# Scratch column allocation for the state-space parameter arithmetic in `ssm_params`

A Trainium2 kernel in Tile, reviewed for correctness before it was run.

## The reference

~~~python
import math
import jax, jax.numpy as jnp
from jax import lax
import numpy as np
D_MODEL = 1024
BATCH = 1
SEQ = 1024
DEPTH = 1
D_FF = 2816
SSM_WIDTH = 512
SSM_GROUP = 16
SSM_GROUPS = SSM_WIDTH // SSM_GROUP
SSM_STATE = 64
DT_MIN = 1e-3
DT_MAX = 1e-1
ATT_HEADS = 8
ATT_HEAD_DIM = 64
ATT_WIDTH = ATT_HEADS * ATT_HEAD_DIM
GRID_W = 64
WIN_H = 8
WIN_W = 16
IN_COLS = SSM_WIDTH + 3 * ATT_WIDTH + 2 * D_MODEL
SPLITS = (SSM_WIDTH,
          SSM_WIDTH + ATT_WIDTH,
          SSM_WIDTH + 2 * ATT_WIDTH,
          SSM_WIDTH + 3 * ATT_WIDTH,
          SSM_WIDTH + 3 * ATT_WIDTH + D_MODEL)
EPS = 1e-6
NEG_INF = -1e30
kernel_name = "hybrid_s5_natten_macaron_encoder"
def rms_norm(x, gain):
    xf = x.astype(jnp.float32)
    inv = lax.rsqrt(jnp.mean(xf * xf, axis=-1, keepdims=True) + EPS)
    return (xf * inv * gain.astype(jnp.float32)).astype(x.dtype)
def swiglu(x, w_gate, w_up, w_down):
    return (jax.nn.silu(x @ w_gate) * (x @ w_up)) @ w_down
def _complex_scan_combine(left, right):
    a1r, a1i, b1r, b1i = left
    a2r, a2i, b2r, b2i = right
    return (a1r * a2r - a1i * a2i,
            a1r * a2i + a1i * a2r,
            a2r * b1r - a2i * b1i + b2r,
            a2r * b1i + a2i * b1r + b2i)
def s5_direction(u, a_re, a_im, log_dt, b_re, b_im, c_re, c_im, reverse):
    f32 = jnp.float32
    dt = jnp.exp(log_dt.astype(f32))[:, None]
    lam_re = a_re.astype(f32)
    lam_im = a_im.astype(f32)
    zr, zi = lam_re * dt, lam_im * dt
    mag = jnp.exp(zr)
    lb_re, lb_im = mag * jnp.cos(zi), mag * jnp.sin(zi)
    den = lam_re * lam_re + lam_im * lam_im
    nr, ni = lb_re - 1.0, lb_im
    f_re = (nr * lam_re + ni * lam_im) / den
    f_im = (ni * lam_re - nr * lam_im) / den
    br, bi = b_re.astype(f32), b_im.astype(f32)
    bb_re = f_re[..., None] * br - f_im[..., None] * bi
    bb_im = f_re[..., None] * bi + f_im[..., None] * br
    uf = u.astype(f32)
    bu_re = jnp.einsum('blgc,gpc->blgp', uf, bb_re)
    bu_im = jnp.einsum('blgc,gpc->blgp', uf, bb_im)
    seq_len = u.shape[1]
    a_shape = (1, seq_len) + lb_re.shape
    a_seq_re = jnp.broadcast_to(lb_re, a_shape)
    a_seq_im = jnp.broadcast_to(lb_im, a_shape)
    _, _, s_re, s_im = lax.associative_scan(
        _complex_scan_combine, (a_seq_re, a_seq_im, bu_re, bu_im),
        reverse=reverse, axis=1)
    return (jnp.einsum('blgp,gcp->blgc', s_re, c_re.astype(f32))
            - jnp.einsum('blgp,gcp->blgc', s_im, c_im.astype(f32)))
def neighbourhood_attention_2d(q, k, v, rpb):
    bsz, seq_len, _ = q.shape
    rows = seq_len // GRID_W
    kh = min(WIN_H, rows)
    grid = (bsz, rows, GRID_W, ATT_HEADS, ATT_HEAD_DIM)
    qg = q.reshape(grid) * (ATT_HEAD_DIM ** -0.5)
    kg = k.reshape(grid)
    vg = v.reshape(grid)
    r = jnp.arange(rows)
    row_start = jnp.clip(r - kh // 2, 0, rows - kh)
    row_idx = row_start[:, None] + jnp.arange(kh)[None, :]
    k_band = kg[:, row_idx]
    v_band = vg[:, row_idx]
    col = jnp.arange(GRID_W)
    col_start = jnp.clip(col - WIN_W // 2, 0, GRID_W - WIN_W)
    col_mask = ((col[None, :] >= col_start[:, None])
                & (col[None, :] < col_start[:, None] + WIN_W))
    scores = jnp.einsum('brqhd,brkchd->bhrqkc', qg, k_band).astype(jnp.float32)
    dr = row_idx - r[:, None] + (WIN_H - 1)
    dc = jnp.clip(col[None, :] - col[:, None], -(WIN_W - 1), WIN_W - 1) + (WIN_W - 1)
    bias = rpb.astype(jnp.float32)[:, dr[:, None, :, None], dc[None, :, None, :]]
    scores = jnp.where(col_mask[:, None, :], scores + bias[None], NEG_INF)
    probs = jax.nn.softmax(scores, axis=(-2, -1)).astype(v.dtype)
    out = jnp.einsum('bhrqkc,brkchd->brqhd', probs, v_band)
    return out.reshape(bsz, seq_len, ATT_WIDTH)
def setup_inputs(seed: int = 0) -> dict:
    key = jax.random.key(seed)
    ks = iter(jax.random.split(key, 40))
    f32 = jnp.float32
    def nrm(shape, scale):
        return jax.random.normal(next(ks), shape, f32) * scale
    def gain(shape):
        return 1.0 + nrm(shape, 0.01)
    L_ = DEPTH
    G, P, C = SSM_GROUPS, SSM_STATE, SSM_GROUP
    a_im_init = jnp.broadcast_to(jnp.pi * jnp.arange(P, dtype=f32), (L_, G, P))
    def log_dt():
        return jax.random.uniform(next(ks), (L_, G), f32,
                                  minval=math.log(DT_MIN), maxval=math.log(DT_MAX))
    inp = {}
    inp["x"] = nrm((BATCH, SEQ, D_MODEL), 1.0)
    inp["ffn1_norm"] = gain((L_, D_MODEL))
    inp["ffn1_w_gate"] = nrm((L_, D_MODEL, D_FF), D_MODEL ** -0.5)
    inp["ffn1_w_up"] = nrm((L_, D_MODEL, D_FF), D_MODEL ** -0.5)
    inp["ffn1_w_down"] = nrm((L_, D_FF, D_MODEL), D_FF ** -0.5)
    inp["mix_norm"] = gain((L_, D_MODEL))
    inp["w_in"] = nrm((L_, D_MODEL, IN_COLS), D_MODEL ** -0.5)
    inp["ssm_a_re_fwd"] = -0.5 + nrm((L_, G, P), 0.01)
    inp["ssm_a_im_fwd"] = a_im_init + nrm((L_, G, P), 0.01)
    inp["ssm_log_dt_fwd"] = log_dt()
    inp["ssm_b_re_fwd"] = nrm((L_, G, P, C), (2.0 * C) ** -0.5)
    inp["ssm_b_im_fwd"] = nrm((L_, G, P, C), (2.0 * C) ** -0.5)
    inp["ssm_c_re_fwd"] = nrm((L_, G, C, P), P ** -0.5)
    inp["ssm_c_im_fwd"] = nrm((L_, G, C, P), P ** -0.5)
    inp["ssm_a_re_bwd"] = -0.5 + nrm((L_, G, P), 0.01)
    inp["ssm_a_im_bwd"] = a_im_init + nrm((L_, G, P), 0.01)
    inp["ssm_log_dt_bwd"] = log_dt()
    inp["ssm_b_re_bwd"] = nrm((L_, G, P, C), (2.0 * C) ** -0.5)
    inp["ssm_b_im_bwd"] = nrm((L_, G, P, C), (2.0 * C) ** -0.5)
    inp["ssm_c_re_bwd"] = nrm((L_, G, C, P), P ** -0.5)
    inp["ssm_c_im_bwd"] = nrm((L_, G, C, P), P ** -0.5)
    inp["ssm_d"] = nrm((L_, SSM_WIDTH), 1.0)
    inp["ssm_w_glu"] = nrm((L_, SSM_WIDTH, SSM_WIDTH), SSM_WIDTH ** -0.5)
    inp["ssm_b_glu"] = nrm((L_, SSM_WIDTH), 0.02)
    inp["att_rpb"] = nrm((L_, ATT_HEADS, 2 * WIN_H - 1, 2 * WIN_W - 1), 0.02)
    inp["w_branch_ssm"] = nrm((L_, SSM_WIDTH, D_MODEL), SSM_WIDTH ** -0.5)
    inp["w_branch_att"] = nrm((L_, ATT_WIDTH, D_MODEL), ATT_WIDTH ** -0.5)
    inp["w_out"] = nrm((L_, D_MODEL, D_MODEL), D_MODEL ** -0.5)
    inp["ffn2_norm"] = gain((L_, D_MODEL))
    inp["ffn2_w_gate"] = nrm((L_, D_MODEL, D_FF), D_MODEL ** -0.5)
    inp["ffn2_w_up"] = nrm((L_, D_MODEL, D_FF), D_MODEL ** -0.5)
    inp["ffn2_w_down"] = nrm((L_, D_FF, D_MODEL), D_FF ** -0.5)
    inp["final_norm"] = gain((D_MODEL,))
    return inp
def reference(x, ffn1_norm, ffn1_w_gate, ffn1_w_up, ffn1_w_down, mix_norm, w_in,
              ssm_a_re_fwd, ssm_a_im_fwd, ssm_log_dt_fwd, ssm_b_re_fwd, ssm_b_im_fwd,
              ssm_c_re_fwd, ssm_c_im_fwd,
              ssm_a_re_bwd, ssm_a_im_bwd, ssm_log_dt_bwd, ssm_b_re_bwd, ssm_b_im_bwd,
              ssm_c_re_bwd, ssm_c_im_bwd,
              ssm_d, ssm_w_glu, ssm_b_glu, att_rpb, w_branch_ssm, w_branch_att, w_out,
              ffn2_norm, ffn2_w_gate, ffn2_w_up, ffn2_w_down, final_norm):
    bsz, seq_len, _ = x.shape
    h = x
    for layer in range(DEPTH):
        h = h + 0.5 * swiglu(rms_norm(h, ffn1_norm[layer]), ffn1_w_gate[layer],
                             ffn1_w_up[layer], ffn1_w_down[layer])
        u = rms_norm(h, mix_norm[layer])
        z = u @ w_in[layer]
        z_ssm, z_q, z_k, z_v, g_ssm, g_att = jnp.split(z, SPLITS, axis=-1)
        us = z_ssm.reshape(bsz, seq_len, SSM_GROUPS, SSM_GROUP)
        y_fwd = s5_direction(us, ssm_a_re_fwd[layer], ssm_a_im_fwd[layer], ssm_log_dt_fwd[layer],
                             ssm_b_re_fwd[layer], ssm_b_im_fwd[layer],
                             ssm_c_re_fwd[layer], ssm_c_im_fwd[layer], False)
        y_bwd = s5_direction(us, ssm_a_re_bwd[layer], ssm_a_im_bwd[layer], ssm_log_dt_bwd[layer],
                             ssm_b_re_bwd[layer], ssm_b_im_bwd[layer],
                             ssm_c_re_bwd[layer], ssm_c_im_bwd[layer], True)
        y_s = (y_fwd + y_bwd).reshape(bsz, seq_len, SSM_WIDTH) \
            + ssm_d[layer].astype(jnp.float32) * z_ssm.astype(jnp.float32)
        y_s = jax.nn.gelu(y_s.astype(x.dtype))
        y_s = y_s * jax.nn.sigmoid(y_s @ ssm_w_glu[layer] + ssm_b_glu[layer])
        branch_ssm = y_s @ w_branch_ssm[layer]
        y_a = neighbourhood_attention_2d(z_q, z_k, z_v, att_rpb[layer])
        branch_att = y_a @ w_branch_att[layer]
        merged = jax.nn.sigmoid(g_ssm) * branch_ssm + jax.nn.sigmoid(g_att) * branch_att
        h = h + merged @ w_out[layer]
        h = h + 0.5 * swiglu(rms_norm(h, ffn2_norm[layer]), ffn2_w_gate[layer],
                             ffn2_w_up[layer], ffn2_w_down[layer])
    return rms_norm(h, final_norm)
_drawn_inputs = setup_inputs
def setup_inputs(seed=0):
    import zlib
    import numpy as np
    out = dict(_drawn_inputs(seed))
    spreads = {}
    factors = {'ffn1_norm': 8.0,
     'mix_norm': 8.0,
     'ssm_a_re_fwd': 64.0,
     'ssm_a_im_fwd': 28.152,
     'ssm_log_dt_fwd': 200.0,
     'ssm_b_re_fwd': 39.984,
     'ssm_b_im_fwd': 38.752,
     'ssm_c_re_fwd': 40.184,
     'ssm_c_im_fwd': 39.256,
     'ssm_a_re_bwd': 64.0,
     'ssm_a_im_bwd': 26.84,
     'ssm_log_dt_bwd': 200.0,
     'ssm_b_re_bwd': 200.0,
     'ssm_b_im_bwd': 38.128,
     'ssm_c_re_bwd': 38.312,
     'ssm_c_im_bwd': 37.912,
     'ssm_b_glu': 64.0,
     'att_rpb': 64.0,
     'ffn2_norm': 170.943,
     'final_norm': 165.41}
    for name, (base, spread) in spreads.items():
        noise = np.random.default_rng([zlib.crc32(name.encode()), seed]).standard_normal(out[name].shape)
        drawn = base * np.exp(spread * noise) if base else spread * noise
        out[name] = __import__('jax').numpy.asarray(drawn.astype(out[name].dtype))
    for name, factor in factors.items():
        out[name] = (out[name] * factor).astype(out[name].dtype)
    return out
~~~

## The kernel before

This version produced NaN or inf:

~~~text
NonfiniteError: sp_3636 has 4096 nonfinite elements, 100%
~~~

Parts that the change does not touch are left out, as marked.

~~~python
import itertools
import math
import concourse.bass as bass
import concourse.tile as tile
from concourse import mybir
F32 = mybir.dt.float32
F32R = mybir.dt.float32r
I32 = mybir.dt.int32
AF = mybir.ActivationFunctionType
ALU = mybir.AluOpType
PSUM = bass.MemoryType.PSUM
DRAM = bass.MemoryType.DRAM
P = 128
KD = 8
NT = 1024
HALF = 512
NF = 22
EPS = 1e-6
BIG = 1e30
G1, GM, G2, GF, DS, BG = 0, 8, 16, 24, 32, 36
NVEC = 40
WHOLE = slice(0, HALF)
NG = 32
NB = 16
RL = 240
PACE, LEAD = 7, 48
GELU = (12, 8)
FILL = (36, 6, 6)
FETCH, RATE, GLU, LATE = 16, (0, 4, 4, 2), 23, 29
def hs(half):
    return slice(half * HALF, half * HALF + HALF)
RAWS, PARTS = 4, 8
FILLED, ACT, TAIL = 7, 26, 3
NP = NF // 2
FIRST = (1, 2, 6, 7, 5, 4, 3)
THEN = (1, 6, 2, 7, 5, 4, 3)
class Weights:
# ... lines 38 to 49 left out
    def plan_pairs(self, pairs, order, later=None):
        for p, q in order:
            if p not in self.pairs:
                self.pairs[p] = {"raw": len(self.raws)}
                self.raws.extend(pairs[p])
# ... lines 55 to 67 left out
    def load(self, upto):
        while self.loaded < min(upto, len(self.raws)) and self.live < RAWS:
            src = self.raws[self.loaded]
            n = src.shape[1]
            raw = self.pool.tile([P, 1024], F32, tag="wr", name="wr", bufs=RAWS)
# ... lines 73 to 79 left out
    def blocks(self, p):
# ... lines 81 to 87 left out
        s3, s2, s4 = (self.spool.tile([P, HALF], F32, tag="ws4", name="ws", bufs=6) for _ in range(3))
# ... lines 89 to 92 left out
    def step(self, n=1):
        for _ in range(min(n, len(self.steps))):
            self.steps.pop(0)()
    def prepare_one(self):
        nc, u = self.nc, self.units[self.split]
        if u[0] == "u":
# ... lines 99 to 102 left out
            hi, lo = (self.pool.tile([P, 1024], F32R, tag="wp", name="wp", bufs=PARTS) for _ in (0, 1))
# ... lines 104 to 111 left out
        else:
# ... lines 113 to 123 left out
            t = self.pool.tile([P, 1024], F32R, tag="wp", name="wp", bufs=PARTS)
# ... lines 125 to 130 left out
            else:
                for i, left in st["left"].items():
                    if q in left:
                        left.remove(q)
                        if not left:
                            self.drop(st["raw"] + i)
        if self.split in self.jobs:
            self.job(*self.jobs.pop(self.split))
        self.split += 1
        self.load(len(self.raws))
# ... lines 141 to 155 left out
    def next(self, ahead=2):
        if ahead is not None:
            self.prepare(self.at + 1 + ahead)
        got = self.parts.pop(self.at)
        self.at += 1
        return got
class Body:
# ... lines 163 to 166 left out
    def bank(self, name="ps"):
        return self.psum.tile([P, HALF], F32, tag="ps", name=name, bufs=8)
    def pair(self, dt, name, pool=None, tag="b"):
        pool = pool or self.big
        return [pool.tile([P, HALF], dt, tag=tag, name=f"{name}{i}") for i in (0, 1)]
    def square_add(self, st, h, eng=None, sl=WHOLE):
        nc, n = self.nc, h.shape[1]
        if "acc" not in st:
            st["acc"] = self.const.tile([P, HALF], F32, tag="acc", name="acc", bufs=2)
            nc.scalar.activation(out=st["acc"][:, sl], in_=h, func=AF.Square)
        else:
            sq = self.const.tile([P, HALF], F32, tag="sq", name="sq", bufs=2)
# ... lines 179 to 189 left out
    def rstd(self, st, half, then=None, n=HALF, keep=True, at=0):
# ... lines 191 to 194 left out
        new = lambda x: self.const.tile([P, 8], F32, tag=x, name=x, bufs=2)
        y = self.rt[half] = new("rt")
        self.rsqrt(y[:, : 2 * m], ps[:, : 2 * m], new("rtt")[:, : 2 * m], new("rtm")[:, : 2 * m])
        diag = self.const.tile([P, HALF], F32, tag="sq", name="diag", bufs=2)
# ... lines 199 to 203 left out
        def spread():
            ps = self.bank()
            self.mm(ps[:, :n], self.ones, diag[:, :n])
            if keep:
                self.rs[half] = self.const.tile([P, HALF], F32, tag="rs", name="rs", bufs=2)
# ... lines 209 to 212 left out
    def enter(self, h, k, half, gcol, u, pool, tag):
        nc = self.nc
        n = ACT if tag == "act" else None
        hi = pool.tile([P, HALF], F32R, tag=tag, name="uh", bufs=n)
        lo = pool.tile([P, HALF], F32R, tag=tag, name="ul", bufs=n)
# ... lines 218 to 250 left out
    def passes(self, banks, w, cols, xh, xl, ks, halves=(0, 1), first=True, last=True):
        wh, wl = w
        n = len(ks)
        for part, xs in ((wh, (xh, xl)), (wl, (xh,))):
            for i, k in enumerate(ks):
                for j, x in enumerate(xs):
                    for half in halves:
                        st = first and part is wh and i == 0 and j == 0
                        sp = last and part is wl and i == n - 1
                        self.mm(banks[half], part[:, cols(i)], x[k][half], st, sp)
                        yield
    def run(self, gen):
# ... lines 263 to 291 left out
    def combine(self, x, gcol=None):
# ... lines 293 to 300 left out
        small = lambda: self.tmp.tile([P, HALF], F32, tag="act", name="tf", bufs=ACT)
        def part(q, j, src, big):
            T.setdefault(q, ([], []))
            pool, tag, n = (self.big, "b", None) if j < big else (self.tmp, "act", ACT)
            hi, lo = (pool.tile([P, HALF], F32R, tag=tag, name="tq", bufs=n) for _ in (0, 1))
# ... lines 306 to 318 left out
        def pre(j):
            gh, d = (self.big.tile([P, HALF], F32, tag="b", name="tf") for _ in (0, 1))
# ... lines 321 to 371 left out
    def work(self, n=1):
        for _ in range(min(n, len(self.todo))):
            self.todo.pop(0)()
    def gate_up_plain(self, f, uh, ul, after):
        W = self.W
# ... lines 377 to 387 left out
    def evac_plain(self, f, gate, up, half):
        nc = self.nc
        sg, a = (self.tmp.tile([P, HALF], F32, tag="act", name=n, bufs=ACT) for n in ("sg", "a"))
# ... lines 391 to 398 left out
    def gate_up(self, plain, after):
# ... lines 400 to 402 left out
        st = {f: {} for f in fs}
        bank_of = {1: "a", 2: "a", 6: "b", 7: "b", 4: "b", 5: "c", 3: "c"}
        add = lambda o, u, v: nc.vector.tensor_tensor(out=o, in0=u, in1=v, op=ALU.add)
        new = lambda n: self.tmp.tile([P, HALF], F32, tag="act", name=n, bufs=ACT)
        for n, (f, q) in enumerate(order):
            s = st[f]
            wh, wl = W.next(None)
            first = q in (1, 6, 5)
            if first:
                s[bank_of[q]] = self.bank()
            ps = s[bank_of[q]]
            xh, xl = self.T[q]
            go_on = not first
            for j in range(4):
                c = slice(j * P, j * P + P)
                self.mm(ps, wh[:, c], xh[j], first and j == 0, False, go_on)
                self.mm(ps, wh[:, c], xl[j], False, False, go_on)
            for j in range(4):
                c = slice(j * P, j * P + P)
                self.mm(ps, wl[:, c], xh[j], False, j == 3, go_on)
            if q == 1:
                s["t"] = new("t")
                nc.scalar.copy(s["t"], ps)
            elif q == 6:
                s["u"] = new("u")
                add(s["u"], s["t"], ps)
            elif q == 7:
                s["v"] = new("v")
                add(s["v"], s["t"], ps)
            elif q == 5:
                add(s["v"], s["v"], ps)
                nc.scalar.activation(out=s["v"], in_=s["v"], func=AF.Silu, scale=-1.0)
            elif q == 4:
                add(s["t"], s["t"], ps)
                nc.scalar.activation(out=s["t"], in_=s["t"], func=AF.Silu, scale=-1.0)
            elif q == 3:
                add(s["u"], s["u"], ps)
                nc.vector.tensor_tensor(out=s["u"], in0=s["u"], in1=s["v"], op=ALU.mult)
                nc.vector.tensor_tensor(out=s["t"], in0=s["t"], in1=s["a"], op=ALU.mult)
                self.activated(f, s["t"], s["u"], s["v"])
                st[f] = None
            W.fill(FILLED)
            after(n)
            if n > 3:
                self.work()
    def feed(self, steps, plain, others={}):
        rest = {2: ("T3",), 4: ("t1",), 5: ("T1", "t4"), 7: ("T4",), 9: ("B22",)}
        last = 7 * (NF - plain) - 1
        def after(n):
            self.poke()
            for x in rest.get(n, ()):
                steps[x]()
            if n in others:
                others[n]()
            if n == last - 5:
                for i in range(2):
                    self.down_load(i)
            if n == last - 1:
                self.down_split(0)
        self.early = ({}, {})
        self.gate_up(plain, after)
    def down_load(self, n):
        raw, parts = self.early
        if n < 7 * NP and n not in raw and n not in parts:
            raw[n] = self.tmp.tile([P, HALF], F32, tag="act", name="ar", bufs=ACT)
            self.nc.sync.dma_start(out=raw[n], in_=self.tq[THEN[n // NP] - 1, n % NP])
    def down_split(self, n):
        raw, parts = self.early
        if n < 7 * NP and n not in parts:
            hi, lo = (self.tmp.tile([P, HALF], F32R, tag="act", name="ap", bufs=ACT) for _ in (0, 1))
            self.split(hi, lo, raw.pop(n))
            parts[n] = (hi, lo)
    def feed_down(self, h, src, done, spans, side=iter(())):
        nc, W = self.nc, self.W
        parts = self.early[1]
        loads = [(k, half) for ks, half in ((range(4), 1), (range(4, KD), 0), (range(4, KD), 1), (range(4), 0)) for k in ks]
        def load():
            if loads:
                k, half = loads.pop(0)
                nc.sync.dma_start(out=h[k][half], in_=src[k][:, hs(half)])
        blocks = {
            1: (((0, 1), (1, 0), (1, 1)), False), 6: (((0, 1),), False), 2: (((0, 0),), True),
            7: (((1, 1),), False), 5: (((1, 1),), True), 4: (((1, 0),), True),
        }
        banks, todo = {}, self.todo
        def product(w, x, i, bank, sl, first, last, go_on):
            (wh, wl), (xh, xl) = w, x
            c = slice(i * P, i * P + P)
            o = bank[:, sl]
            self.mm(o, wh[:, c], xh[:, sl], first, False, go_on)
            self.mm(o, wh[:, c], xl[:, sl], False, False, go_on)
            self.mm(o, wl[:, c], xh[:, sl], False, last, go_on)
        def add(i, row, half, bank, ends, sl=WHOLE):
            t, c = h[4 * row + i][half][:, sl], (0.5, -0.5)[row]
            nc.vector.scalar_tensor_tensor(out=t, in0=bank[:, sl], scalar=c, in1=t, op0=ALU.mult, op1=ALU.add)
            if ends:
                done(4 * row + i, half, sl)
        work = self.work
        at = 0
        for q in THEN:
            first = q in (1, 6, 5)
            key = {1: 0, 2: 0, 6: 1, 7: 1, 4: 1, 5: 0, 3: 0}[q]
            if first:
                banks[key] = [self.bank() for _ in range(4)]
            mine = banks[key]
            for p in range(NP - TAIL * (q == 3)):
                for n in range(at + 1, at + 5):
                    self.down_load(n)
                w = W.next(3)
                x = parts.pop(at)
                for i in range(4):
                    product(w, x, i, mine[i], WHOLE, first and p == 0, p == NP - 1, not first)
                for n in (at + 1, at + 2):
                    self.down_split(n)
                load()
                work(2 if q == 6 or p < 2 else 1)
                self.poke()
                next(side, None)
                at += 1
            if q != 3:
                work(NF)
                into, ends = blocks[q]
                for row, half in into:
                    for i in range(4):
                        todo.append(lambda i=i, row=row, half=half, mine=mine, ends=ends: add(i, row, half, mine[i], ends))
        last = range(at, at + TAIL)
        units = [W.next(1 if n == at + TAIL - 1 else 2) for n in last]
        for n in last:
            self.down_load(n)
        for n in last:
            self.down_split(n)
        ended = []
        for j, sl in enumerate(spans):
            for i in range(4):
                for n in last:
                    product(units[n - at], parts[n], i, mine[i], sl, False, n == last[-1], True)
                while ended:
                    add(*ended.pop(0))
                ended.append((i, 0, 1, mine[i], True, sl))
                work()
                self.poke()
        while ended:
            add(*ended.pop(0))
        work(NF)
    def ssm_params(self):
        nc = self.nc
        tile = lambda name: self.big.tile([P, HALF], F32, tag="b", name=name)
        view = lambda t, o, *n: t[:, o : o + math.prod(n)].rearrange(
            "p (a b) -> p a b" if len(n) == 2 else "p (a b c) -> p a b c", **dict(zip("abc", n))
        )
        scratch, scratch4, kept, sines = (tile(n) for n in ("sp", "sc", "kept", "sines"))
        powers = [tile("lpow"), tile("lpow")]
        L = [view(t, 0, 9, NG) for t in powers]
        raw = view(powers[0], 9 * NG, 3, NG)
        nc.sync.dma_start(out=raw, in_=self.a["ssm_p"])
        are, aim, ldt = raw[:, 0, :], raw[:, 1, :], raw[:, 2, :]
        count = [0]
        def new():
            o = count[0] % 16 * NG
            count[0] += 1
            return scratch[:, o : o + NG]
        def tt(x, y, op, out=None):
            out = new() if out is None else out
            nc.vector.tensor_tensor(out=out, in0=x, in1=y, op=op)
            return out
        def ts(x, s1, op0, s2=None, op1=None, out=None):
            out = new() if out is None else out
            if op1 is None:
                nc.vector.tensor_scalar(out=out, in0=x, scalar1=s1, scalar2=None, op0=op0)
            else:
                nc.vector.tensor_scalar(out=out, in0=x, scalar1=s1, scalar2=s2, op0=op0, op1=op1)
            return out
        def stt(x, s, y, op0, op1, out=None):
            out = new() if out is None else out
            nc.vector.scalar_tensor_tensor(out=out, in0=x, scalar=s, in1=y, op0=op0, op1=op1)
            return out
        MAGIC = 12582912.0
        def nearest(x, scale):
            n = ts(x, scale, ALU.mult, MAGIC, ALU.add)
            return ts(n, MAGIC, ALU.subtract, out=n)
        def exp(x):
            x = ts(x, -104.0, ALU.max, 89.0, ALU.min)
            n = nearest(x, 1.44269504088896341)
            yield
            r = stt(n, -0.693359375, x, ALU.mult, ALU.add)
            stt(n, 2.12194440e-4, r, ALU.mult, ALU.add, out=r)
            t = ts(r, 1.9875691500e-4, ALU.mult)
            for c in (1.3981999507e-3, 8.3334519073e-3, 4.1665795894e-2, 1.6666665459e-1):
                stt(t, c, r, ALU.add, ALU.mult, out=t)
                yield
            z = tt(r, r, ALU.mult)
            stt(t, 5.0000001201e-1, z, ALU.add, ALU.mult, out=t)
            tt(t, r, ALU.add, out=t)
            ts(t, 1.0, ALU.add, 2.0, ALU.mult, out=t)
            ts(n, 126.0, ALU.add, 0.0, ALU.max, out=n)
            yield
            e = new()
            nc.vector.tensor_scalar(out=e.bitcast(I32), in0=n, scalar1=8388608.0, scalar2=None, op0=ALU.mult)
            return tt(t, e, ALU.mult, out=t)
        def sincos(x):
            n = nearest(x, 2.0 / math.pi)
            yield
            r = stt(n, -1.5703125, x, ALU.mult, ALU.add)
            stt(n, -4.837512969970703125e-4, r, ALU.mult, ALU.add, out=r)
            stt(n, -7.54978995489188216e-8, r, ALU.mult, ALU.add, out=r)
            yield
            ts(r, -0.8, ALU.max, 0.8, ALU.min, out=r)
            q = nearest(n, 0.25)
            stt(q, -4.0, n, ALU.mult, ALU.add, out=q)
            yield
            z = tt(r, r, ALU.mult)
            s = ts(z, -1.9515295891e-4, ALU.mult, 8.3321608736e-3, ALU.add)
            tt(s, z, ALU.mult, out=s)
            yield
            stt(s, -1.6666654611e-1, z, ALU.add, ALU.mult, out=s)
            tt(s, r, ALU.mult, out=s)
            tt(s, r, ALU.add, out=s)
            yield
            c = ts(z, 2.443315711809948e-5, ALU.mult, -1.388731625493765e-3, ALU.add)
            tt(c, z, ALU.mult, out=c)
            yield
            stt(c, 4.166664568298827e-2, z, ALU.add, ALU.mult, out=c)
            tt(c, z, ALU.mult, out=c)
            stt(z, -0.5, c, ALU.mult, ALU.add, out=c)
            ts(c, 1.0, ALU.add, out=c)
            yield
            ea = ts(q, 0.0, ALU.is_equal)
            eb = ts(q, 1.0, ALU.is_equal)
            ec = ts(q, -1.0, ALU.is_equal)
            yield
            tt(eb, ec, ALU.subtract, out=eb)
            tt(q, q, ALU.mult, out=q)
            ts(q, 4.0, ALU.is_equal, out=q)
            tt(ea, q, ALU.subtract, out=ea)
            yield
            sn = tt(s, ea, ALU.mult)
            t = tt(c, eb, ALU.mult)
            tt(sn, t, ALU.add, out=sn)
            yield
            tt(c, ea, ALU.mult, out=c)
            tt(s, eb, ALU.mult, out=s)
            tt(c, s, ALU.subtract, out=c)
            return sn, c
        dt = yield from exp(ldt)
        zr, zi = tt(are, dt, ALU.mult), tt(aim, dt, ALU.mult)
        mag = yield from exp(zr)
        yield
        sn, cs = yield from sincos(zi)
        yield
        def cmul(o, x, y, n):
            t, u = (view(scratch4, o, 4, NG)[:, :n] for o in (0, 4 * NG))
            tt(x[0], y[0], ALU.mult, out=t)
            tt(x[1], y[1], ALU.mult, out=u)
            tt(t, u, ALU.subtract, out=o[0])
            yield
            tt(x[0], y[1], ALU.mult, out=t)
            tt(x[1], y[0], ALU.mult, out=u)
            tt(t, u, ALU.add, out=o[1])
        def lam(k, n=1):
            return (L[0][:, k : k + n, :], L[1][:, k : k + n, :])
        def wide(k, n):
            return tuple(x.to_broadcast([P, n, NG]) for x in lam(k))
        nc.vector.memset(L[0][:, 0, :], 1.0)
        nc.vector.memset(L[1][:, 0, :], 0.0)
        tt(mag, cs, ALU.mult, out=L[0][:, 1, :])
        tt(mag, sn, ALU.mult, out=L[1][:, 1, :])
        yield from cmul(lam(2), lam(1), lam(1), 1)
        yield from cmul(lam(3, 2), lam(1, 2), wide(2, 2), 2)
        yield from cmul(lam(5, 4), lam(1, 4), wide(4, 4), 4)
        self.PW, self.PO = (
            [tile(n).rearrange("p (b c g s) -> p b c g s", b=NB, c=2, g=2) for _ in (0, 1)] for n in ("pw", "po")
        )
        for c in (0, 1):
            for i in (0, 1):
                for o, x, y in (
                    (self.PW[c], L[c][0:64, 0:8, :], L[c][64:128, 7::-1, :]),
                    (self.PO[c], L[c][0:64, 1:9, :], L[c][64:128, 8:0:-1, :]),
                ):
                    for half, z in ((slice(0, 64), x), (slice(64, 128), y)):
                        nc.scalar.copy(o[half, :, i], z.rearrange("p s (b g) -> p b g s", g=2))
                        yield
        den = tt(are, are, ALU.mult)
        t = tt(aim, aim, ALU.mult)
        tt(den, t, ALU.add, out=den)
        nc.vector.reciprocal(t, den)
        nr, ni = ts(L[0][:, 1, :], 1.0, ALU.subtract), L[1][:, 1, :]
        self.f = view(kept, 0, 2, NG)
        u, v = tt(nr, are, ALU.mult), tt(ni, aim, ALU.mult)
        yield
        tt(u, v, ALU.add, out=u)
        tt(u, t, ALU.mult, out=self.f[:, 0, :])
        yield
        tt(ni, are, ALU.mult, out=u)
        tt(nr, aim, ALU.mult, out=v)
        tt(u, v, ALU.subtract, out=u)
        tt(u, t, ALU.mult, out=self.f[:, 1, :])
        yield
        self.rho = kept[:, 2 * NG : 3 * NG]
        tt(mag, mag, ALU.mult, out=mag)
        tt(mag, mag, ALU.mult, out=mag)
        tt(mag, mag, ALU.mult, out=self.rho)
        self.cosines = view(kept, 3 * NG, 7, NG)
        self.sines = view(sines, 0, 7, 2, NG)
        for i in range(9):
            t, u = tt(cs, cs, ALU.mult), tt(sn, sn, ALU.mult)
            v = tt(cs, sn, ALU.mult)
            yield
            if i > 1:
                cs, sn = self.cosines[:, i - 2], self.sines[:, i - 2, 1]
            tt(t, u, ALU.subtract, out=cs)
            ts(v, 2.0, ALU.mult, out=sn)
            if i > 1:
                nc.scalar.activation(out=self.sines[:, i - 2, 0], in_=sn, func=AF.Copy, scale=-1.0)
            yield
    def ssm_quad(self, q):
        nc, pool = self.nc, self.ssm
        gs = slice(8 * q, 8 * q + 8)
        bc = pool.tile([P, 8, 64], F32, name="bc", bufs=1)
        nc.sync.dma_start(out=bc, in_=self.a["ssm_bc"][:, gs, :])
        yield
        bs, cs = (pool.tile([P, 4, 3, 2, 16], F32, tag=n, name=n, bufs=2) for n in ("bs", "cs"))
        pad = pool.tile([P, 4, 2, 2, 2, 16], F32, name="pad", bufs=2)
        t = pool.tile([P, 4, 2, 16], F32, tag="bt", name="bt", bufs=1)
# ... lines 726 to 740 left out
        flat = pool.tile([P, 2, 4, 32], F32, tag="sy", name="flat", bufs=1)
# ... lines 742 to 748 left out
        o = pool.tile([P, P], F32, tag="bt", name="k0o", bufs=1)
# ... lines 750 to 756 left out
    def ssm_wide(self, b):
# ... lines 758 to 762 left out
        place = lambda n, m: pool.tile([P, 2, 2, 8, 16], F32, tag=n, name=n, bufs=m)
        st["le"] = place("le", 2)
        st["lo"] = place("lo", 6)
        for o, w, x, y in ((st["le"], self.PW, bb, bi), (st["lo"], self.PO, cc, ci)):
            t = pool.tile([P, 2, 2, 8, 16], F32, tag="ta", name="lt", bufs=1)
# ... lines 768 to 775 left out
    def ssm_table(self, b):
        nc, pool, st = self.nc, self.ssm, self.ss[b]
        m = lambda o, x, y, op: nc.vector.tensor_tensor(out=o, in0=x, in1=y, op=op)
        if b % 4 == 0:
            tab = self.tab = pool.tile([P, 2, 8, P], F32, tag="tab", name="tab", bufs=1)
# ... lines 781 to 783 left out
            for i in range(7):
# ... lines 785 to 787 left out
                y = pool.tile([P, 2, 8, 64], F32, tag="ty", name="ty", bufs=1)[:, :, :, 0:n]
                m(new, old, self.cosines[:, i, gs].unsqueeze(1).unsqueeze(3).to_broadcast(sh), ALU.mult)
                m(y, old[:, ::-1], self.sines[:, i, :, gs].unsqueeze(3).to_broadcast(sh), ALU.mult)
                m(new, new, y, ALU.add)
        st["tab"] = (self.tab, slice(2 * (b % 4), 2 * (b % 4) + 2))
    def ssm_operands(self, b):
# ... lines 794 to 799 left out
        let = pool.tile([P, 2, 2, P], F32, tag="let", name="let", bufs=2)
# ... lines 801 to 812 left out
        o = pool.tile([32, 2, P], F32, tag="ko", name="ko", bufs=1)
# ... lines 814 to 817 left out
    def ssm_loads(self, b):
        nc, pool, st = self.nc, self.ssm, self.ss[b]
        st["m"] = pool.tile([P, 2, P], F32, tag="mm", name="sm", bufs=3)
        st["u"] = pool.tile([P, 2, P], F32, tag="su", name="su", bufs=3)
# ... lines 822 to 827 left out
    def ssm_enter(self, b):
# ... lines 829 to 833 left out
        e = pool.tile([P, 2, 2, P], F32, tag="ev", name="ev", bufs=1)
# ... lines 835 to 837 left out
    def rotate(self, x, st):
# ... lines 839 to 842 left out
        ta = pool.tile([P, 2, 2 * P], F32, tag="ta", name="ta", bufs=1)
        tb = pool.tile([P, 2, 2 * P], F32, tag="tb", name="tb", bufs=1)
# ... lines 845 to 848 left out
    def ssm_scan(self, b):
# ... lines 850 to 852 left out
        w = pool.tile([P, 2, 2, P], F32, tag="ev", name="ww", bufs=1)
# ... lines 854 to 874 left out
    def ssm_leave(self, b):
        nc, pool, st = self.nc, self.ssm, self.ss.pop(b)
        ps = self.bank()[:, 0 : 2 * P]
        for g in (0, 1):
# ... lines 879 to 882 left out
        y = pool.tile([P, 2, P], F32, tag="sy", name="sy", bufs=1)
# ... lines 884 to 887 left out
    def ssm_steps(self):
        self.sx = self.ssm.tile([P, 2, 2, P], F32, name="sx", bufs=1)
# ... lines 890 to 940 left out
    def ssm_inputs(self, u):
# ... lines 942 to 945 left out
        def leave(c, banks):
            z = self.ssm.tile([P, NT], F32, tag="z", name="z", bufs=1)
# ... lines 948 to 960 left out
        for c in range(4):
# ... lines 962 to 969 left out
            if c:
                while self.later:
                    self.poke()
                while waiting:
                    leave(*waiting.pop(0))
    def gates(self, u):
        nc, W = self.nc, self.W
        for c in range(16):
# ... lines 978 to 980 left out
            for half in (0, 1):
                g = self.big.tile([P, HALF], F32, tag="b", name="g")
                nc.scalar.copy(g, banks[half])
                nc.scalar.dma_start(out=self.gs[c, :, hs(half)], in_=g)
    def values(self, u, V):
        nc, W = self.nc, self.W
        for half in (0, 1):
# ... lines 988 to 1000 left out
            for t in range(4):
                v = self.big.tile([P, HALF], F32, tag="b", name="V")
                nc.scalar.activation(out=v, in_=banks[t], func=AF.Copy, scale=self.rt[half][:, 2 * t : 2 * t + 1])
                V.append(v)
    def heads(self, u):
        nc, W = self.nc, self.W
        box = {}
        def queries_keys(hp, own, stage):
            got = []
            for which in (0, 1):
# ... lines 1011 to 1020 left out
                new = lambda: place[0].tile([P, HALF], F32R, tag=place[1], name="qk", bufs=place[2])
                hi, lo = ([new(), new()] for _ in (0, 1))
                scale = 1.0 if which else -0.125
                for half in (0, 1):
                    t = stage.tile([P, HALF], F32, tag="st", name="qt", bufs=4)
# ... lines 1026 to 1033 left out
    def attend(self, V, queries_keys, box, y, s, at):
        nc, pool = self.nc, self.mix
        bm = self.bm
        def fill(n):
            for _ in range(n):
                if next(filler, "end") == "end" and not jobs and not loaded:
                    next(ahead, None)
        def window(c):
# ... lines 1042 to 1055 left out
        def soften(h, c, ps):
# ... lines 1057 to 1060 left out
            s = pool.tile([P, 384], F32, tag="s", name="s", bufs=6)
            sm = pool.tile([P, 4], F32, tag="sm", name="sm", bufs=6)
# ... lines 1063 to 1077 left out
        def turn(c, s):
# ... lines 1079 to 1083 left out
            pt = pool.tile([P, 384], F32, tag="pt", name="pt", bufs=4)
# ... lines 1085 to 1087 left out
        def values(hp, c, pt):
# ... lines 1089 to 1098 left out
            if c % 4 == 3 and hp < 3:
                t = pool.tile([P, HALF], F32, tag="yh", name="yh", bufs=2)
                nc.vector.tensor_copy(t, ps)
                nc.sync.dma_start(out=self.ya[hp, :, hs(half)], in_=t)
            elif c % 4 == 3:
                hi, lo = (self.big.tile([P, HALF], F32R, tag="b", name="at") for _ in (0, 1))
# ... lines 1105 to 1117 left out
        for n in range(end + 3):
# ... lines 1119 to 1135 left out
            if 0 <= n - 3 < end:
                values(*items[n - 3], stage.pop(n - 3))
            if n > FETCH:
                while loaded:
                    self.fetched(loaded.pop(0))
            for _ in range(RATE[min(max(n - FETCH, 0), len(RATE) - 1)]):
                if jobs and (len(jobs) > 6 or n > GLU + 4 and len(jobs) > 2 or n >= LATE):
                    loaded.append(self.fetch(jobs.pop(0), pool))
        self.run(ahead)
        self.run(ending)
    def bias(self, h):
        nc, pool = self.nc, self.pre
        raw = pool.tile([P, 384], F32, tag="raw", name="raw", bufs=1)
# ... lines 1149 to 1151 left out
        for i in (0, 1):
            if h // 2 % 2:
                t = self.const.tile([P, HALF], F32, tag=("acc", "sq")[h % 2], name="bm", bufs=2)[:, :384]
            else:
                t = pool.tile([P, 384], F32, tag="bm", name="bm", bufs=4)
            nc.gpsimd.tensor_tensor(out=t, in0=self.mask[:, i, :], in1=raw[:, ::-1], op=ALU.subtract)
            self.bm[h].append(t)
    def ssm_outputs(self, i):
        nc = self.nc
        y = self.tmp.tile([P, NT], F32, tag="y", name="y", bufs=2)
        nc.sync.dma_start(out=y, in_=self.ys[i * P : i * P + P])
        return y
    def gelu(self):
# ... lines 1165 to 1169 left out
        for n in range(9):
            i, j = n // 2, n % 2
            if n < 8:
                if j == 0:
                    if i < 3:
                        ys[i + 1] = self.ssm_outputs(i + 1)
                    fs[i] = [self.tmp.tile([P, HALF], F32, tag="yf", name="yf", bufs=4) for _ in (0, 1)]
                yj = ys[i][:, hs(j)]
                q = qs[n] = self.tmp.tile([P, HALF], F32, tag="gq", name="gq", bufs=2)
# ... lines 1179 to 1181 left out
            if n:
                i, j = (n - 1) // 2, (n - 1) % 2
                q, yj = qs.pop(n - 1), ys[i][:, hs(j)]
                nc.scalar.activation(out=q, in_=q, func=AF.Tanh, scale=math.sqrt(2.0 / math.pi))
                for half in (0, 1):
# ... lines 1187 to 1196 left out
    def glu(self, y, held):
        nc, W = self.nc, self.W
        for d in range(4):
# ... lines 1200 to 1202 left out
            for half in (0, 1):
                g = self.big.tile([P, HALF], F32, tag="b", name="gy")
# ... lines 1205 to 1208 left out
        for d, half, _ in held:
            t = self.big.tile([P, HALF], F32, tag="b", name="gt")
# ... lines 1211 to 1213 left out
    def glu_end(self, y, held, s):
# ... lines 1215 to 1225 left out
        for i, (d, half, g) in enumerate(held):
            sigmoid(i + 2)
            times(i + 1)
            hi, lo = (self.big.tile([P, HALF], F32R, tag="b", name="sp") for _ in (0, 1))
# ... lines 1230 to 1232 left out
    def fetch(self, job, pool):
        t = pool.tile([P, HALF], F32, tag="st", name="ft", bufs=4)
        self.nc.sync.dma_start(out=t, in_=job[1][job[2], :, hs(job[3])])
        return job, t
    def fetched(self, got):
        (out, _, i, half, scale), t = got
        nc = self.nc
        hi, lo = (self.big.tile([P, HALF], F32R, tag="b", name="fp") for _ in (0, 1))
# ... lines 1241 to 1245 left out
    def merge_ahead(self, a):
        W = self.W
# ... lines 1248 to 1254 left out
    def merge(self, s, a):
        nc, W = self.nc, self.W
        mh, ml, g, bs, ended = [], [], {}, {}, []
        def load():
            if loads:
                d, half = loads.pop(0)
                ready.append((d, half))
                for i in (0, 1):
                    t = self.tmp.tile([P, HALF], F32, tag="act", name="gl", bufs=ACT) if d else self.big.tile(
# ... lines 1264 to 1284 left out
        for _ in range(4):
            scaled(ready[0])
            sigmoid(ready.pop(0))
        ahead, ba = self.ahead
        for d in (0, 1):
# ... lines 1290 to 1292 left out
        for d in range(KD):
            w = ahead.pop(0) if ahead else W.next()
            pool, tag, n = (self.big, "b", None) if d < 4 else (self.tmp, "act", ACT)
            hi, lo = ([pool.tile([P, HALF], F32R, tag=tag, name="m", bufs=n) for _ in (0, 1)] for _ in (0, 1))
            for half in (0, 1):
                x, y = g.pop((d, 0, half)), g.pop((d, 1, half))
                ps = bs.pop((d, half)) if d < 2 else product(s, w, 0, half)
                nc.vector.tensor_tensor(out=x, in0=x, in1=ps, op=ALU.mult)
                ps = product(a, w, 4, half, (3,), ba.pop((d, half))) if d < 2 else product(a, w, 4, half)
                nc.vector.tensor_tensor(out=y, in0=y, in1=ps, op=ALU.mult)
                nc.gpsimd.tensor_tensor(out=x, in0=x, in1=y, op=ALU.add)
                while ended:
                    self.split(*ended.pop(0))
                ended.append((hi[half], lo[half], x))
                if d and ready:
                    scaled(ready[0])
                    sigmoid(ready.pop(0))
                if d and (d, half) > (1, 0):
                    load()
            mh.append(hi)
            ml.append(lo)
        self.split(*ended.pop(0))
        return mh, ml
    def project(self, m, h, done):
# ... lines 1317 to 1325 left out
    def build(self):
        nc, tc, a = self.nc, self.tc, self.a
        pool = lambda name, bufs=1, **kw: tc.tile_pool(name=name, bufs=bufs, **kw)
        with pool("const") as const, pool("w", 3) as wp, pool("big", 48) as big, pool("dram", space=DRAM) as dram, pool(
            "psum", 8, space=PSUM
        ) as psum, tc.manual_schedule():
# ... lines 1332 to 1334 left out
            scratch = lambda name, shape: dram.tile(shape, F32, name=name)
            self.zs = scratch("zs", [NB, P, 2, P])
            self.ys = scratch("ys", [4 * P, NT])
            self.rows = scratch("rows", [NG, 16, RL])
            self.k0s = scratch("k0s", [4, P, P])
            self.gs = scratch("gs", [16, P, NT])
            self.ya = scratch("ya", [4, P, NT])
            self.sd = scratch("sd", [4, P, NT])
            self.hd = scratch("hd", [KD, P, NT])
            self.tq = scratch("tq", [7, NP, P, HALF])
            self.sums = {i: scratch(f"sums{i}", [4, NP, P, HALF]) for i in (1, 2)}
            self.hm = scratch("hm", [KD, P, NT])
            self.plan_ffn(W, 1, a["wg1"], a["wu1"], a["wd1"], 3)
            self.plan_mix(W)
            self.plan_ffn(W, 2, a["wg2"], a["wu2"], a["wd2"], 0)
            h = [self.pair(F32, "h") for _ in range(KD)]
            self.vecs = const.tile([P, NVEC], F32, name="vecs")
# ... lines 1352 to 1358 left out
            self.ident = const.tile([P, P], F32, name="ident")
            nc.sync.dma_start(out=self.ident, in_=a["ident"])
            self.ones = const.tile([P, P], F32, name="ones")
            nc.vector.memset(self.ones, 1.0 / NT)
            self.eps = const.tile([P, 1], F32, name="eps")
            nc.vector.memset(self.eps, EPS)
            um = self.new_u()
            with pool("ffn1", 2) as self.tmp:
# ... lines 1367 to 1369 left out
                def square(k, half):
                    t = self.tmp.tile([P, HALF], F32, tag="act", name="sq", bufs=ACT)
# ... lines 1372 to 1391 left out
                def after1(n):
# ... lines 1393 to 1396 left out
                    if n == KD:
                        W.prepare(6)
                        self.evac_plain(*held.pop(0))
                        self.evac_plain(*held.pop(0))
                def after2(n):
                    if n == 4:
                        self.evac_plain(*held.pop(0))
                        self.evac_plain(*held.pop(0))
                    if n in more:
                        steps[more[n]]()
# ... lines 1407 to 1424 left out
                steps["T2"]()
                self.feed(steps, 3, {0: lambda: self.evac_plain(*held.pop(0)), 3: lambda: self.evac_plain(*held.pop(0))})
                h2 = [self.pair(F32, "h") for _ in range(KD)]
                mix_done = self.normed(h2, GM, um, ((big, "b"), (big, "b")))
# ... lines 1429 to 1434 left out
            with pool("ssm") as self.ssm:
                self.ss = {}
                g = self.ssm_steps()
                V = []
# ... lines 1439 to 1442 left out
                self.run(g)
                self.PW = self.PO = self.cosines = self.sines = self.rho = self.f = None
            yp, s, at = (([[None, None] for _ in range(4)], [[None, None] for _ in range(4)]) for _ in (0, 1, 2))
            with pool("pre") as self.pre:
                self.bm = {}
                self.mask = self.pre.tile([P, 2, 384], F32, name="mask")
# ... lines 1449 to 1462 left out
            with pool("ffn2", 2) as self.tmp:
# ... lines 1464 to 1512 left out
                def done2(d, half, sl):
# ... lines 1514 to 1516 left out
                    for i in range(len(spans)) if at is None else (at,):
                        if spans[i][0] == half:
                            ended[i] += 1
                            if i < last:
                                tt = h[d][half][:, spans[i][1]]
                                nc.scalar.activation(out=tt, in_=tt, func=AF.Copy, scale=self.vecs[:, GF + d : GF + d + 1])
                    if at is not None and ended[at] == KD:
                        then = lambda rs: finish(at, rs)
                        self.defer(
# ... lines 1526 to 1576 left out
def program(nc, arrays):
    a = {
        n: nc.dram_tensor(f"in_{n}", v.shape, mybir.dt.from_np(v.dtype), kind="ExternalInput").ap()
        for n, v in arrays.items()
    }
    out = nc.dram_tensor("out", (KD, P, NT), F32, kind="ExternalOutput").ap()
# ... lines 1583 to 1595 left out
~~~

## The change

`ssm_params` computes the discretised state-space parameters on VectorE: exponentials, sine and cosine, powers, and angle doublings. It works in small [128, 32] scratch columns. Every intermediate that has no explicit destination now gets its own column, carved from a "sp" tile of the "b" tag, and a further tile is taken when sixteen columns are used up. Values with long lives, such as `mag`, `cs` and `sn`, then stay intact, and each tile's slot returns to the pool after the tile's last use.

~~~diff
--- before.py
+++ after.py
@@ -549,19 +549,20 @@
         tile = lambda name: self.big.tile([P, HALF], F32, tag="b", name=name)
         view = lambda t, o, *n: t[:, o : o + math.prod(n)].rearrange(
             "p (a b) -> p a b" if len(n) == 2 else "p (a b c) -> p a b c", **dict(zip("abc", n))
         )
-        scratch, scratch4, kept, sines = (tile(n) for n in ("sp", "sc", "kept", "sines"))
+        scratch4, kept, sines = (tile(n) for n in ("sc", "kept", "sines"))
         powers = [tile("lpow"), tile("lpow")]
         L = [view(t, 0, 9, NG) for t in powers]
         raw = view(powers[0], 9 * NG, 3, NG)
         nc.sync.dma_start(out=raw, in_=self.a["ssm_p"])
         are, aim, ldt = raw[:, 0, :], raw[:, 1, :], raw[:, 2, :]
-        count = [0]
+        spare = []
         def new():
-            o = count[0] % 16 * NG
-            count[0] += 1
-            return scratch[:, o : o + NG]
+            if not spare:
+                t = tile("sp")
+                spare.extend(t[:, o : o + NG] for o in range(0, HALF, NG))
+            return spare.pop()
         def tt(x, y, op, out=None):
             out = new() if out is None else out
             nc.vector.tensor_tensor(out=out, in0=x, in1=y, op=op)
             return out
~~~

## The check

The check is the build for the chip, then a run in the instruction-level simulator with its race detector on. The run must end, and the outputs must be finite and agree with the reference within bounds. The ways it can end:

A. it passes
B. a data race: two accesses to the same memory (SBUF, PSUM or DRAM) that nothing orders, a PSUM bank conflict among them
C. a semaphore race: a wait that different increments can meet, or an increment or clear that is not ordered with a wait and can change what the wait sees
D. deadlock or hang: instructions wait on each other for ever, whether the build finds the cycle, the simulator stops, or the run times out
E. NaN or inf turns up in an output or on the way
F. wrong values: finite, but they differ from the reference by more than the check allows
G. a read of memory that was never written or still holds another tile's data, or an access out of bounds
H. the build refuses the kernel: no space, an operand or instruction that the hardware rules do not allow, or a check of the builder such as low-precision accumulation
I. the chip stops the program with an error

## The review, before the run

**What the old code did.** The ring had 16 columns. Counting `new()` calls from 0: the first `exp` takes 0–5, `zr`/`zi` 6–7, and the second `exp` 8–13 with `mag` in 11. `sincos` takes 14–24, which wraps to put `cs` in column 3 and `sn` in column 7. Then `den`, `t`, `nr`, `u`, `v` take 25–29, so `nr` lands on column 11 and destroys `mag` before `rho` is formed.

In the doubling loop, trip 0 takes columns 14, 15, 0 and trip 1 takes 1, 2, 3. There `v` is the same column as `cs`, so `ts(v, 2.0, ...)` reads the new cosine.

`log_dt` is scaled by 200, so it is at most about -460 and `dt` is 0. Hence `cs`=1 and `sn`=0, and trip 1 yields 1+2i. Seven squarings give a modulus of 5^64, about 5e44, so trip 8 overflows. All 128×32 = 4096 elements of one sp column go nonfinite, exactly as reported. The ring accounts for the whole failure.

**After the change.** No column is handed out twice: `spare.pop()` removes it, and `range(0, HALF, NG)` gives 16 disjoint columns per tile. `mag` survives to `rho`. `t`, `u`, `v` are distinct from `cs`, `sn`, so the in-place trips 0 and 1 are right. From trip 2 the products read the old pair before `cs, sn` are rebound.

**Values with dt = 0.**
- In `exp`, `ldt` clamps to -104, n is -150, n+126 clamps to 0, the exponent bits are 0, and `dt` is 0.
- `exp(zr)` gives 2·0.5 = 1.
- `sincos(0)` gives sn=0 and c=1.
- `den` is about 1000 or more, so its reciprocal is finite and `f` is 0, matching the reference.
- `rho`=1, cosines are 1 and sines are 0.

**Slots, the place that deserves the least trust.** There are 6+2+6+11+5+27 = 57 calls, hence four sp tiles instead of one, out of 48 "b" slots.
- Tile 1 is last used at `rho` (it holds `mag`). Tile 2 holds `cs`/`sn` and is last read in trip 2. Tile 3 begins at trip 0's `v`. About two are live together, one more than before. Even if all four were held, it is three more.
- The likely driver is `side` in `feed_down`, although the call itself is not shown. The generator has 64 yields, so 65 `next` calls, and the main loop makes 7·11−3 = 74. It would end around `at`=64, in the q=4 block, before the last two output blocks are entered.
- By then the q=2 and q=5 blocks may have turned h tiles into hi/lo pairs: about 8 h plus 16 u. Adding the nine other parameter tiles and two to four sp gives about 35–37. Even with all 16 h tiles still held, it is 45 at most. No slot cycle is visible.
- The later peak, with 32 u tiles and V, comes after sp is dead.

**Ordering.** Each column is written at once by the operation that requested it, so no unwritten column is read; unused columns of tile 4 are never touched. Arithmetic on sp stays on VectorE, and Tile tracks reads and slot reuse, so there is no hand-written semaphore to miscount.

**Shapes and capacity.** `t[:, o : o + NG]` is [128, 32] as before, and `e.bitcast(I32)` is on a 4-byte column. `powers[0]` uses 288+96 columns, `kept` 320 and `sines` 448, all within 512. `cmul` has its own tile and its outputs do not alias its inputs.

**Remaining risk.** The earlier run stopped in the parameter stage, so this version's scan, attention and second FFN have not been exercised. Large norm gains (8 and 171) stress precision there, but the visible code carries hi/lo F32R splits and nothing shown is plainly wrong.

Chances: A 78%, B 2%, C 1%, D 4%, E 4%, F 6%, G 2%, H 2%, I 1%.

Forecast: A

## The result

The version passed the check. It also gave the right result on a Trainium2 chip.

## Why

**What the earlier run decides.** The version before the change stopped with `sp_3636 has 4096 nonfinite elements, 100%`. 4096 is 128 × 32, one column of scratch, and "sp" is the name of the scratch tile of `ssm_params` (`glu_end` uses the name too, for [128, 512] tiles, but the count points to a scratch column). The ring `o = count[0] % 16 * NG` reused a column after sixteen requests, whether or not its value was still needed.

Numbering the requests from 0:
- `mag` is request 11 and `nr` is request 27, so both fall on column 11.
- `cs` is request 19, column 3. The `v` of trip `i = 1` is request 35, also column 3.

In trip 1, `tt(t, u, ALU.subtract, out=cs)` overwrote `v` before `ts(v, 2.0, ALU.mult, out=sn)` read it. With `log_dt` at -460 or lower, `dt` is 0 and the pair is (1, 0). The clash turned it into (1, 2).

Trips 2 to 7 square that pair six times, to a modulus of 5^32, about 2.3e22. In trip 8 `cs*cs` passes the fp32 limit. All 4096 elements hold the same number, hence 100%.

**Why the new version stays finite.** `return spare.pop()` removes a column when it hands it out. `range(0, HALF, NG)` gives sixteen columns that do not overlap, and a new tile is taken only when the list is empty. No two of the 57 requests get the same column of the same tile, so `v` differs from `cs`, and `mag` is intact when `rho` is formed. The pair stays at (1, 0) through all nine trips.

`spare[-1]` without the removal would have made requests share columns again (not run).

**Slots.** The 57 requests need four tiles of tag "b" where one served before; the pool has 48 slots. Last uses limit the overlap. Tile 1 (requests 0–15) ends with `mag` at `rho`. Tile 2 (16–31) holds `cs` and `sn`, last read in trip 2. Tile 3 starts at the `v` of trip 0. The build found no cycle over slots. How close the pool comes to 48 is not shown.

**Order.** Each column is first written by the instruction for which it was requested, so no unwritten byte is read. VectorE writes all of it. The framework tracks read-after-write and slot release, and the race detector reported nothing.

**What the evidence does not settle.** These inputs hardly test the repaired values. With `dt` = 0 the reference has `nr` = 0 and `ni` = 0, so `f_re`, `f_im`, `bb` and the whole scan output are 0. By the same arithmetic `self.f` is 0 in the kernel.

A finite but wrong `rho` would therefore probably not show. The old ring gave such a one, 0 in place of 1, because `nr` lay on the column of `mag`. Only inf or NaN survives multiplication by that zero. Whether `exp`, `sincos` and the doublings are accurate for ordinary time steps was not run. The lines that use `self.f` and `self.rho` are left out above, so this is an inference from the reference and `ssm_params`.

## On a chip

The Trainium skill's page "VectorE: DVE Perf Modes" says that a VectorE instruction can read stale data from the one just before it unless something makes it wait, and this code is a long chain of tiny dependent VectorE instructions. Whether the simulator models that is not shown. The chip run gave the right result, though with these inputs a stale but finite parameter might not have shown.

## The review in hindsight

The forecast was right. The deciding step was the count of `new()` calls: "There `v` is the same column as `cs`, so `ts(v, 2.0, ...)` reads the new cosine." It led from a column number to 1+2i, to 5^64 and to the 4096 elements of the message, so the change could be matched to the whole reported failure. The slot budget was worked with numbers and hedged where the caller of the generator could not be seen; the build agreed that there is no cycle.

One thing was left undrawn. The review wrote "`f` is 0, matching the reference" but did not go on to say that the scan output of the reference is then zero, so the check says little about `rho` or the tables beyond their being finite. That also made the listed risk of wrong values from the scan smaller than it appeared. It did not affect the letter.

## What to carry to other kernels

When a helper hands out scratch from a ring, number the requests and compare each value's last read with the request one ring length later; in a loop that updates in place, the error of one clash can grow with each trip. When the ring is replaced by fresh allocations, count the tiles that are live at once against the pool. Then put the test's inputs through the reference: if they force a factor to zero, a pass shows that the values multiplied by it are finite, not that they are right.
